# A change to a kernel

A Trainium2 kernel in raw Bass. Each change is traced through the code before it is run; then its result is given, and at the end why.

## The inputs

From the reference program:

~~~python
D_MODEL = 1024
BATCH = 1
SEQ = 256
DEPTH = 2
CHUNK = 64
N_MIXERS = 3
ROPE_THETA = 500000.0
EPS = 1e-6
NEG = -1e30
SWA_HEADS = 16
SWA_KV_HEADS = 2
SWA_HEAD_DIM = 64
SWA_WINDOW = 128
SWA_WINDOW_CHUNKS = SWA_WINDOW // CHUNK
SWA_ROT_DIM = SWA_HEAD_DIM // 4
SWA_QKV_DIM = (SWA_HEADS + 2 * SWA_KV_HEADS) * SWA_HEAD_DIM
SSM_D_INNER = 2 * D_MODEL
SSM_HEAD_DIM = 64
SSM_HEADS = SSM_D_INNER // SSM_HEAD_DIM
SSM_GROUPS = 8
SSM_STATE = 128
SSM_CONV = 4
SSM_BLOCK = CHUNK
SSM_CONV_DIM = SSM_D_INNER + 2 * SSM_GROUPS * SSM_STATE
SSM_IN_DIM = SSM_D_INNER + SSM_CONV_DIM + SSM_HEADS
MLA_HEADS = 16
MLA_Q_RANK = 768
MLA_KV_RANK = 256
MLA_NOPE_DIM = 64
MLA_ROPE_DIM = 32
MLA_V_DIM = 64
MLA_Q_BLOCK = 128
MLA_DOWN_DIM = MLA_Q_RANK + MLA_KV_RANK + MLA_ROPE_DIM
D_FF = 3584
N_EXPERTS = 8
TOP_K = 2
kernel_name = 'hybrid_swa_ssd_mla_moe_trunk'
~~~

The reference program's inputs, by name, type and shape:

~~~text
x: float32 [1, 256, 1024]
positions: int32 [1, 256]
ln_mix: float32 [2, 1024]
ln_ffn: float32 [2, 1024]
ln_final: float32 [1024]
swa_w_qkv: float32 [1, 1024, 1280]
swa_b_qkv: float32 [1, 1280]
swa_sinks: float32 [1, 16]
swa_w_o: float32 [1, 1024, 1024]
ssm_w_in: float32 [1, 1024, 6176]
ssm_conv_w: float32 [1, 4, 4096]
ssm_conv_b: float32 [1, 4096]
ssm_dt_bias: float32 [1, 32]
ssm_a_log: float32 [1, 32]
ssm_d: float32 [1, 32]
ssm_norm: float32 [1, 2048]
ssm_w_out: float32 [1, 2048, 1024]
mla_w_down: float32 [0, 1024, 1056]
mla_q_norm: float32 [0, 768]
mla_kv_norm: float32 [0, 256]
mla_w_uq: float32 [0, 768, 1536]
mla_w_ukv: float32 [0, 256, 2048]
mla_w_o: float32 [0, 1024, 1024]
ffn_w_gu: float32 [1, 1024, 7168]
ffn_w_down: float32 [1, 3584, 1024]
moe_w_router: float32 [1, 1024, 8]
moe_w_gu: float32 [1, 8, 1024, 7168]
moe_w_down: float32 [1, 8, 3584, 1024]
~~~

## The kernel

This version passes the check below. Parts that the changes do not touch are left out, as marked.

~~~python
import math
from contextlib import ExitStack
import numpy as np
import concourse.bass as bass
from concourse import mybir
ALU = mybir.AluOpType
ACT = mybir.ActivationFunctionType
F32 = mybir.dt.float32
F32R = mybir.dt.float32r
I32 = mybir.dt.int32
AXX = mybir.AxisListType.X
P = 128
T = 256
TT = T // P
D = 1024
KD = D // P
EPS = 1e-6
CH = 64
HEADS, KV, HD = 16, 2, 64
PAIRS = HEADS // 2
QKV = (HEADS + 2 * KV) * HD
ROT = HD // 4
NF = ROT // 2
THETA = 500000.0
FF = 3584
KF = FF // P
NJ = FF // 512
DI = 2 * D
KI = DI // P
G, REP, N = 8, 4, 128
SH = G * REP
CONV = 4
CT = (DI + 2 * G * N) // P
E = 8
RING = 6
SPLIT = 3
SLOT = 2048
LAYER_CHUNKS = 6 * NJ
def build(nc, x, positions, ln_mix, ln_ffn, ln_final, swa_w_qkv, swa_b_qkv, swa_sinks, swa_w_o,
          ssm_w_in, ssm_conv_w, ssm_conv_b, ssm_dt_bias, ssm_a_log, ssm_d, ssm_norm, ssm_w_out,
          ffn_w_gu, ffn_w_down, moe_w_router, moe_w_gu, moe_w_down, out):
    ctx = ExitStack()
    def sb(name, shape, dt=F32):
        return ctx.enter_context(nc.sbuf_tensor(name, shape, dt))
    def sem(name):
        return ctx.enter_context(nc.semaphore(name))
    with ctx:
        def block_of(w, k0, k, a, n):
            return w.rearrange("(k p) n -> p k n", p=P)[:, k0:k0 + k, a:a + n]
        def halves(w, a, n):
            return [[(block_of(w, k0, 4, a, n), 4, 0, n)] for k0 in (0, 4)]
        B0, C0 = DI + DI, DI + DI + G * N
# ... lines 53 to 73 left out
        GR0, SO0, MOE0 = Z0 + 8, Z0 + 8 + 2 * G, Z0 + 8 + 2 * G + KI // 2
        assert len(stream) == MOE0 and MOE0 % RING == 0 and LAYER_CHUNKS % RING == 0
        ring = sb("ring", [P, RING, SLOT])
        w_hi = sb("w_hi", [P, SPLIT, SLOT], F32R)
        w_lo = sb("w_lo", [P, SPLIT, SLOT], F32R)
        slot_loaded = [sem(f"slot_loaded{r}") for r in range(RING)]
        hi_ready = sem("hi_ready")
        lo_ready = sem("lo_ready")
        chunk_used = sem("chunk_used")
        def loads_until(n):
            return sum(16 * len(stream[m]) for m in range(n % RING, n + 1, RING))
        slot_base = [loads_until(MOE0 - RING + r) for r in range(RING)]
        def chunk(n, w):
            return tuple(v[:, n % SPLIT, 0:SLOT // w * w].rearrange("p (k n) -> p k n", n=w)
                         for v in (w_hi, w_lo))
# ... lines 89 to 93 left out
        ident = sb("ident", [P, P])
# ... lines 95 to 98 left out
        jlt = sb("jlt", [P, E, E])
# ... lines 100 to 102 left out
        sinks_in = sb("sinks_in", [P, HEADS])
        sinks = sb("sinks", [P, HEADS])
        dtb = sb("dtb", [P, SH])
        alog = sb("alog", [P, SH])
        dsk = sb("dsk", [P, SH])
        dtw = sb("dtw", [P, KD, SH])
        rw = sb("rw", [P, KD, E])
        pos_i = sb("pos_i", [P, TT], I32)
# ... lines 111 to 119 left out
        def phase(**shapes):
            with ExitStack() as held:
                return [held.enter_context(nc.sbuf_tensor(name, [P, *s[0]], s[1]))[:] for name, s in shapes.items()]
# ... lines 123 to 127 left out
        brow = prob[:].rearrange("p a b c -> p (a b c)")[:, 0:QKV]
        rtmp = pT[:].rearrange("p a b -> p (a b)")[:, 0:4 * (HEADS + KV) * NF]
        vecs = pT[:, 8]
        cwr = pT[:, 9]
# ... lines 132 to 138 left out
        m_sg, m_hh, m_hT_hi, m_hT_lo, xgT_hi, xgT_lo, sel, gsel, gselT, yg, gfin, cmp8 = phase(
            m_sg=((1, 512), F32), m_hh=((1, 512), F32), m_hT_hi=((KF, P), F32R), m_hT_lo=((KF, P), F32R),
            xgT_hi=((KD, P), F32R), xgT_lo=((KD, P), F32R), sel=((TT, P), F32), gsel=((TT, P), F32),
            gselT=((TT, P), F32), yg=((D,), F32), gfin=((D,), F32), cmp8=((2, TT, E * E), F32))
        bank = [ctx.enter_context(nc.psum_tensor(f"bank{i}", [P, 512], F32)) for i in range(8)]
        def place_of(head):
            return (head % 2) * PAIRS + head // 2
        x_loaded, pos_loaded, vec_loaded, bc_loaded, bias_loaded, dtw_loaded = map(
            sem, ("x_loaded", "pos_loaded", "vec_loaded", "bc_loaded", "bias_loaded", "dtw_loaded"))
# ... lines 148 to 170 left out
        gain_loaded = sem("gain_loaded")
        hT_his, hT_los, o_los, f_This, c_yTg, c_yThi, m_This, m_xghi = map(
            sem, ("hT_his", "hT_los", "o_los", "f_This", "c_yTg", "c_yThi", "m_This", "m_xghi"))
        block = ctx.enter_context(nc.Block())
        @block.sync
        def _(sp):
            for n, pieces in enumerate(stream):
                if n >= RING:
                    sp.wait_ge(lo_ready, n - RING + 1)
                for src, k, a, w in pieces:
                    width = sum(p[3] for p in pieces)
                    dst = ring[:, n % RING, 0:k * width].rearrange("p (k n) -> p k n", n=width)
                    sp.dma_start(dst[:, :, a:a + w], src).then_inc(slot_loaded[n % RING], 16)
            sp.wait_ge(r_passes, 1)
            passes = sp.value_load(passes_i[0:1, 0:1], min_val=E, max_val=2 * E)
            with sp.Fori(0, passes, E) as first:
                with sp.Fori(0, E) as e:
                    for c in range(LAYER_CHUNKS):
                        sp.wait_ge(lo_ready, (first + e) * LAYER_CHUNKS + (MOE0 + c - RING + 1))
                        if c < 4 * NJ:
                            src = block_of(moe_w_gu[0, e], (c % 2) * 4, 4, (c // 2 % 2) * FF + (c // 4) * 512, 512)
                        else:
                            src = block_of(moe_w_down[0, e], 2 * (c - 4 * NJ), 2, 0, D)
                        dst = ring[:, c % RING, :].rearrange("p (k n) -> p k n", n=512 if c < 4 * NJ else D)
                        sp.dma_start(dst, src).then_inc(slot_loaded[c % RING], 16)
            sp.wait_ge(out_ready, TT)
            sp.dma_start(out[0].rearrange("(t p) d -> p t d", p=P), xs[:]).then_inc(out_stored, 16)
            sp.wait_ge(out_stored, 16)
        @block.gpsimd
        def _(pool_e):
            pool_e.memset(ident[:], 0.0)
            pool_e.memset(tri[:], 1.0)
            pool_e.memset(tri_lt[:], 1.0)
            pool_e.memset(ones[:], 1.0)
            pool_e.memset(jlt[:], 1.0)
            for i in range(NF):
                pool_e.memset(invf[:, i:i + 1], float(np.float32(THETA ** (-2.0 * i / ROT))))
            pool_e.iota(places[:], [[1, P]], base=0, channel_multiplier=0,
                        allow_small_or_imprecise_dtypes=True)
            pool_e.drain()
            pool_e.affine_select(out=ident[:], in_=ident[:], compare_op=ALU.not_equal, fill=1.0, base=0,
                                 pattern=[[-1, P]], channel_multiplier=1)
            pool_e.affine_select(out=tri[:], in_=tri[:], compare_op=ALU.is_ge, fill=0.0, base=0,
                                 pattern=[[1, P]], channel_multiplier=-1)
            pool_e.affine_select(out=tri_lt[:], in_=tri_lt[:], compare_op=ALU.is_ge, fill=0.0, base=-1,
                                 pattern=[[1, P]], channel_multiplier=-1)
            pool_e.affine_select(out=jlt[:], in_=jlt[:], compare_op=ALU.is_ge, fill=0.0, base=-1,
                                 pattern=[[1, E], [-1, E]], channel_multiplier=0)
            pool_e.drain()
            pool_e.memset(flag[:], 0.0).then_inc(const_ready, 1)
        @block.scalar
        def _(act):
            act.dma_start(h[:], x[0].rearrange("(t p) d -> p t d", p=P)).then_inc(x_loaded, 16)
            act.dma_start(vecs[0:16, :], ln_mix.rearrange("l (k p) -> (l k) p", p=P)).then_inc(vec_loaded, 16)
            act.dma_start(vecs[16:32, :], ln_ffn.rearrange("l (k p) -> (l k) p", p=P)).then_inc(vec_loaded, 16)
            act.dma_start(vecs[32:48, :], ssm_norm.rearrange("l (k p) -> (l k) p", p=P)).then_inc(vec_loaded, 16)
            act.dma_start(vecs[48:80, :], ssm_conv_b.rearrange("l (k p) -> (l k) p", p=P)).then_inc(vec_loaded, 16)
            act.dma_start(cwr[:], ssm_conv_w[0].rearrange("j (k p) -> (j k) p", p=P)).then_inc(vec_loaded, 16)
            for t in range(TT):
                act.dma_start(pos_i[:, t:t + 1], positions[0, t * P:(t + 1) * P].unsqueeze(1)
                              ).then_inc(pos_loaded, 16)
            act.dma_start(brow[0:1, :], swa_b_qkv).then_inc(bias_loaded, 16)
            for dst, src in ((sinks_in, swa_sinks), (dtb, ssm_dt_bias), (alog, ssm_a_log), (dsk, ssm_d)):
                act.dma_start(dst[:], src[0].partition_broadcast(P)).then_inc(bc_loaded, 16)
            act.dma_start(rw[:], moe_w_router[0].rearrange("(k p) e -> p k e", p=P)).then_inc(bc_loaded, 16)
            def norm(q, ready, at_least):
                act.wait_ge(ready, at_least)
                for t in range(TT):
                    act.activation(xs[:, t, :], h[:, t, :], ACT.Square,
                                   accum_out=st[:, q, t:t + 1]).then_inc(sq_done, 1)
                act.wait_ge(var_done, q + 1)
                act.activation(st[:, q, 4:6], st[:, q, 2:4], ACT.Sqrt).then_inc(sqrt_done, 1)
            act.dma_start(dtw[:], block_of(ssm_w_in[0], 0, KD, C0 + G * N, SH)).then_inc(dtw_loaded, 16)
            split = [0]
            def ahead(n):
                while split[0] <= min(n, MOE0 - 1):
                    m = split[0]
                    act.wait_ge(slot_loaded[m % RING], loads_until(m))
                    if m >= SPLIT:
                        act.wait_ge(chunk_used, m - SPLIT + 1)
                    w = sum(p[3] * p[1] for p in stream[m])
                    act.activation(w_hi[:, m % SPLIT, 0:w], ring[:, m % RING, 0:w], ACT.Copy).then_inc(hi_ready, 1)
                    split[0] += 1
            def norm_hi(q):
                for i in range(4):
                    act.wait_ge(hT_done, 4 * q + i + 1)
                    part = (slice(None), slice((i % 2) * 4, (i % 2) * 4 + 4), slice((i // 2) * P, (i // 2 + 1) * P))
                    act.activation(hT_hi[part], hT[part], ACT.Copy).then_inc(hT_his, 1)
            norm(0, x_loaded, 16)
            ahead(1)
# ... lines 261 to 263 left out
            for n, w in enumerate((512, 512, 256)):
                for t in range(TT):
                    ahead(QKV0 + 2 * n + 3)
                    act.wait_ge(*((qkv_mm, n + 1), (chunk_used, QKV0 + 2 * n + 2))[t])
                    act.activation(qkv[:, t, 512 * n:512 * n + w], bank[3 * t + n][:, 0:w],
                                   ACT.Copy).then_inc(qkv_sb, 1)
            for t in range(TT):
                for i in range(3):
# ... lines 272 to 274 left out
                    act.activation(dst, bank[3 * t + i][:, 0:w * P].rearrange("p (a b) -> p a b", b=P),
                                   ACT.Copy).then_inc(qkT_sb, 1)
            for t in range(TT):
                act.wait_ge(sm_sub, t + 1)
                act.activation(prob[:, t], prob[:, t], ACT.Exp)
                act.activation(sm[:, t, 2], sm[:, t, 2], ACT.Exp).then_inc(sm_exp, 1)
            for t in range(TT):
                if t == 1:
                    act.wait_ge(o_mm, 1)
                for i in range(4):
                    act.wait_ge(pT_mm, 4 * t + i + 1)
                    act.activation(pT[:, 4 * i:4 * i + 4, :], bank[4 * t + i][:].rearrange("p (a b) -> p a b", b=P),
                                   ACT.Copy).then_inc(pT_sb, 1)
                act.wait_ge(o_mm, t + 1)
                for i in range(2):
                    act.activation(oT_hi[:, 4 * i:4 * i + 4, t * P:(t + 1) * P],
                                   bank[2 * t + i][:].rearrange("p (a b) -> p a b", b=P),
                                   ACT.Copy).then_inc(o_sb, 1)
            ahead(WO0 + 5)
            norm(1, h_done, 4)
# ... lines 295 to 322 left out
            for n in range(4):
                for t in range(TT):
                    i = 2 * n + t
                    ahead(Z0 + 2 * n + 3)
                    act.wait_ge(*((c_z, n + 1), (chunk_used, Z0 + 2 * n + 2))[t])
                    act.activation(z[:, t, 512 * n:512 * (n + 1)], bank[i % 4][:], ACT.Silu).then_inc(c_zs, 1)
            act.wait_ge(c_pad, 1)
            for s in range(G + 1):
                if s < G:
                    for i in range(2):
                        ahead(GR0 + 2 * s + 3)
                        act.wait_ge(*((c_proj, s + 1), (chunk_used, GR0 + 2 * s + 2))[i])
                        if s >= 1:
                            act.wait_ge(c_conv, s)
                        act.activation(U[:, 2 * i:2 * i + 2, 3:], bank[i][:].rearrange("p (a b) -> p a b", b=T),
                                       ACT.Copy).then_inc(c_u, 1)
                    act.wait_ge(c_conv, s + 1)
                    if s >= 1:
# ... lines 341 to 352 left out
            for i in range(8):
                act.wait_ge(c_yTg, i + 1)
                act.activation(yT_hi[:, 4 * (i % 4):4 * (i % 4) + 4, (i // 4) * P:(i // 4 + 1) * P],
                               yT[:, i % 2].rearrange("p (a b) -> p a b", b=P), ACT.Copy).then_inc(c_yThi, 1)
            ahead(MOE0 - 1)
            norm(3, h_done, 12)
            act.dma_start(gfin, ln_final.partition_broadcast(P)).then_inc(gain_loaded, 16)
            act.wait_ge(r_max, 1)
            act.activation(rt[:, 2], rt[:, 1], ACT.Exp).then_inc(r_exp, 1)
            act.wait_ge(r_passes, 1)
            passes = act.value_load(passes_i[0:1, 0:1], min_val=E, max_val=2 * E)
            def gathered(at):
                for k in range(KD):
                    if k % 4 == 0:
                        act.wait_ge(m_gath, at * 2 + (k // 4 + 1))
                    ins = act.activation(xgT_hi[:, k], bank[6 + k // 4][:, (k % 4) * P:(k % 4 + 1) * P], ACT.Copy,
                                         scale=vT[:, 24 + k:25 + k])
                ins.then_inc(m_xghi, 1)
            gathered(0)
            act.sem_inc(m_silu, 1)
            with act.Fori(0, passes) as it:
                def ahead_e(a, b):
                    for c in range(a, min(b, LAYER_CHUNKS)):
                        act.wait_ge(slot_loaded[c % RING], it * (LAYER_CHUNKS // RING * 16)
                                    + (slot_base[c % RING] + 16 * (c // RING + 1)))
                        act.wait_ge(chunk_used, it * LAYER_CHUNKS + (MOE0 + c - SPLIT + 1))
                        act.activation(w_hi[:, c % SPLIT], ring[:, c % RING], ACT.Copy).then_inc(hi_ready, 1)
                for j in range(NJ):
                    ahead_e(4 * j, 4 * j + 4)
                    act.wait_ge(chunk_used, it * LAYER_CHUNKS + (MOE0 + 4 * j + 2))
                    act.wait_ge(m_h, it * NJ + (1 + j))
                    act.activation(m_sg[:, 0], bank[0][:], ACT.Silu).then_inc(m_silu, 1)
                    if j >= 1:
                        act.wait_ge(m_T, it * NJ + (1 + j))
                        act.activation(m_hT_hi[:, 4 * (j - 1):4 * j, :],
                                       bank[4 + (j - 1) % 2][:].rearrange("p (a b) -> p a b", b=P),
                                       ACT.Copy).then_inc(m_This, 1)
                ahead_e(4 * NJ, 4 * NJ + 1)
                gathered(it + 1)
                ahead_e(4 * NJ + 1, 6 * NJ - 1)
                act.wait_ge(m_T, it * NJ + (1 + NJ))
                act.activation(m_hT_hi[:, KF - 4:KF, :], bank[4 + (NJ - 1) % 2][:].rearrange("p (a b) -> p a b", b=P),
                               ACT.Copy).then_inc(m_This, 1)
                ahead_e(6 * NJ - 1, 6 * NJ)
                for i in range(2):
                    act.wait_ge(*((m_y, it + 1), (chunk_used, it * LAYER_CHUNKS + (MOE0 + LAYER_CHUNKS)))[i])
                    act.activation(yg[:, 512 * i:512 * (i + 1)], bank[2 + i][:], ACT.Copy).then_inc(m_ysb, 1)
            act.wait_ge(var_done, 5)
            act.activation(st[:, 4, 4:6], st[:, 4, 2:4], ACT.Sqrt).then_inc(sqrt_done, 1)
        @block.tensor
        def _(pe):
            def product(o, stat, mov, start, stop):
                pe.matmul(o, stat[0], mov[0], start=start, stop=False)
                pe.matmul(o, stat[0], mov[1], start=False, stop=False)
                return pe.matmul(o, stat[1], mov[0], start=False, stop=stop)
            def part(pair, *at):
                return tuple(v[(slice(None), *at)] for v in pair)
            def have(n):
                pe.wait_ge(lo_ready, n + 1)
            hTs = (hT_hi, hT_lo)
            pe.wait_ge(const_ready, 1)
            pe.wait_ge(vec_loaded, 5 * 16)
            pe.transpose(bank[0][:, 0:80], vecs[0:80, :], ident[0:80, 0:80])
            pe.transpose(bank[0][:, P:2 * P], cwr[:], ident[:]).then_inc(vec_T, 1)
            def norm_T(q):
                for t in range(TT):
                    pe.wait_ge(xs_done, 2 * q + t + 1)
                    for k in range(KD):
                        ins = pe.transpose(bank[4 + 2 * t + k // 4][:, (k % 4) * P:(k % 4 + 1) * P],
                                           xs[:, t, k * P:(k + 1) * P], ident[:])
                        if k % 4 == 3:
                            ins.then_inc(xT_mm, 1)
            norm_T(0)
            pe.wait_ge(bias_loaded, 16)
            pe.wait_ge(vec_sb, 1)
            pe.wait_ge(hT_los, 4)
            for n, w in enumerate((512, 512, 256)):
# ... lines 430 to 432 left out
                for half in range(2):
                    have(QKV0 + 2 * n + half)
                    wv = part(chunk(QKV0 + 2 * n + half, w), slice(0, 4))
                    for t in range(TT):
# ... lines 437 to 440 left out
                        if t == 1 or half == 1:
                            ins.then_inc((qkv_mm, chunk_used)[t], 1)
            for t in range(TT):
                pe.wait_ge(rope_done, t + 1)
# ... lines 445 to 485 left out
            def times_1024(n, stat, outs, done):
                for half in range(2):
                    have(n + half)
                    wv = chunk(n + half, 512)
                    for t in range(TT):
                        for k in range(4):
                            ins = product(outs[t], part(stat, 4 * half + k, slice(t * P, (t + 1) * P)),
                                          part(wv, k), half == 0 and k == 0, half == 1 and k == 3)
                        if t == 1 or half == 1:
                            ins.then_inc((done, chunk_used)[t], 1)
# ... lines 496 to 500 left out
            def f_transposes(j):
                for b in range(TT):
                    pe.wait_ge(f_h, 2 * j + b + 1)
                    if j >= 1:
                        pe.wait_ge(f_Tsb, 2 * (j - 1) + b + 1)
                    for a in range(4):
                        ins = pe.transpose(bank[4 + b][:, a * P:(a + 1) * P], f_hh[:, b, a * P:(a + 1) * P],
                                           ident[:])
                    ins.then_inc(f_T, 1)
# ... lines 510 to 517 left out
            def times_rows(n, stat, k_tiles):
                for c in range(k_tiles // 2):
                    have(n + c)
                    wv = chunk(n + c, D)
                    for k in range(2):
                        for t in range(TT):
                            for i in range(2):
                                ins = product(bank[2 * t + i][:], part(stat, 2 * c + k, slice(t * P, (t + 1) * P)),
                                              part(wv, k, slice(512 * i, 512 * (i + 1))), c == 0 and k == 0,
                                              c == k_tiles // 2 - 1 and k == 1)
                    ins.then_inc(chunk_used, 1)
# ... lines 529 to 549 left out
            for s in range(G + 2):
# ... lines 551 to 579 left out
                if 0 <= g < G:
# ... lines 581 to 597 left out
                    pe.matmul(bank[3][:, T:T + P], XC[:, 2, P:T], XC[:, 3, P:T], start=True,
                              stop=True).then_inc(c_cb, 1)
            for t in range(TT):
                pe.wait_ge(c_yn, t + 1)
# ... lines 602 to 613 left out
            pe.wait_ge(hT_done, 16)
            pe.wait_ge(bc_loaded, 5 * 16)
            for t in range(TT):
                for k in range(KD):
# ... lines 618 to 625 left out
            pe.matmul(bank[1][:, 2 * E:3 * E], ones[:], chosen[:, 0, :], start=True, stop=False)
            pe.matmul(bank[1][:, 2 * E:3 * E], ones[:], chosen[:, 1, :], start=False, stop=True).then_inc(r_cnt, 1)
            pe.wait_ge(r_passes, 1)
            passes = pe.value_load(passes_i[0:1, 0:1], min_val=E, max_val=2 * E)
            def gather(at):
                pe.wait_ge(m_S, at + 2)
                if not isinstance(at, int):
                    pe.wait_ge(m_add, at * 2 + 1)
                for k in range(KD):
                    for t in range(TT):
                        ins = pe.matmul(bank[6 + k // 4][:, (k % 4) * P:(k % 4 + 1) * P],
                                        xs[:, t, k * P:(k + 1) * P], sel[:, t], start=(t == 0), stop=(t == 1))
                    if k % 4 == 3:
                        ins.then_inc(m_gath, 1)
            pe.sem_inc(m_T, 1)
            pe.sem_inc(m_gt, 1)
            gather(-1)
            with pe.Fori(0, passes) as it:
                def have_e(c):
                    pe.wait_ge(lo_ready, it * LAYER_CHUNKS + (MOE0 + c + 1))
                def m_transposes(j):
                    pe.wait_ge(m_h, it * NJ + (1 + j + 1))
                    pe.wait_ge(m_Tsb, it * NJ + (1 + max(j - 1, 0)))
                    for a in range(4):
                        ins = pe.transpose(bank[4 + j % 2][:, a * P:(a + 1) * P], m_hh[:, 0, a * P:(a + 1) * P],
                                           ident[:])
                    ins.then_inc(m_T, 1)
                pe.wait_ge(m_xg, it + 1)
                for j in range(NJ):
                    for gu in range(2):
                        pe.wait_ge((m_silu, m_h)[gu], it * NJ + (1 + j))
                        if j == 0 and gu == 0:
                            pe.wait_ge(m_gtsb, it + 1)
                        for half in range(2):
                            c = 4 * j + 2 * gu + half
                            have_e(c)
                            wv = chunk(c, 512)
                            for k in range(4):
                                ins = product(bank[gu][:], part((xgT_hi, xgT_lo), 4 * half + k), part(wv, k),
                                              half == 0 and k == 0, half == 1 and k == 3)
                            ins.then_inc(chunk_used, 1)
                        if gu == 0 and j >= 1:
                            m_transposes(j - 1)
                gather(it)
                for c in range(2 * NJ):
                    if c == 2 * NJ - 2:
                        m_transposes(NJ - 1)
                    have_e(4 * NJ + c)
                    wv = chunk(4 * NJ + c, D)
                    pe.wait_ge(m_Tsb, it * NJ + (1 + c // 2 + 1))
                    for k in range(2):
                        for i in range(2):
                            ins = product(bank[2 + i][:], part((m_hT_hi, m_hT_lo), 2 * c + k),
                                          part(wv, k, slice(512 * i, 512 * (i + 1))), c == 0 and k == 0,
                                          c == 2 * NJ - 1 and k == 1)
                            if c == 2 * NJ - 1 and k == 1 and i == 0:
                                ins.then_inc(m_y, 1)
                    ins.then_inc(chunk_used, 1)
                pe.wait_ge(m_gs, it + 1)
                pe.wait_ge(m_silu, it * NJ + (1 + NJ))
                for t in range(TT):
                    ins = pe.transpose(bank[0][:, t * P:(t + 1) * P], gsel[:, t], ident[:])
                ins.then_inc(m_gt, 1)
                pe.wait_ge(m_gtsb, it + 2)
                pe.wait_ge(m_ysb, it * 2 + 2)
                pe.wait_ge(m_xg, it + 2)
                for t in range(TT):
                    for i in range(2):
                        ins = pe.matmul(bank[(6, 2)[t] + i][:], gselT[:, t], yg[:, 512 * i:512 * (i + 1)],
                                        start=True, stop=True)
                    ins.then_inc(m_comb, 1)
        @block.vector
        def _(dve):
            def root(q, n, src, var, rooted, v_inc, rooted_at):
                s, v, r, i, u = (src[:, 2 * a:2 * a + 2] for a in (0, 1, 2, 3, 0))
                dve.tensor_scalar(v, s, 1.0 / n, EPS, ALU.mult, ALU.add).then_inc(var, v_inc)
                dve.wait_ge(rooted, rooted_at)
                dve.reciprocal(i, r)
                dve.drain()
                dve.tensor_tensor(u, i, i, ALU.mult)
                dve.drain()
                dve.tensor_tensor(u, u, v, ALU.mult)
                dve.drain()
                dve.tensor_scalar(u, u, -0.5, 1.5, ALU.mult, ALU.add)
                dve.drain()
                dve.tensor_tensor(i, i, u, ALU.mult)
                dve.drain()
                return i
            def norm(q, gain_at):
                dve.wait_ge(sq_done, 2 * q + 2)
                i = root(q, D, st[:, q], var_done, sqrt_done, 1, q + 1)
                for t in range(TT):
                    dve.tensor_scalar(xs[:, t, :], h[:, t, :], i[:, t:t + 1], None, ALU.mult).then_inc(xs_done, 1)
                for t in range(TT):
                    for k in (0, 4):
                        dve.wait_ge(xT_mm, 4 * q + 2 * t + k // 4 + 1)
                        dve.tensor_tensor(hT[:, k:k + 4, t * P:(t + 1) * P],
                                          bank[4 + 2 * t + k // 4][:].rearrange("p (a b) -> p a b", b=P),
                                          vT[:, gain_at + k:gain_at + k + 4].unsqueeze(2).to_broadcast([P, 4, P]),
                                          ALU.mult).then_inc(hT_done, 1)
                        if q < 3 and (t, k) != (0, 0):
                            norm_lo(q, 2 * t + k // 4 - 1)
                if q < 3:
                    norm_lo(q, 3)
            def norm_lo(q, i):
                dve.wait_ge(hT_his, 4 * q + i + 1)
                part = (slice(None), slice((i % 2) * 4, (i % 2) * 4 + 4), slice((i // 2) * P, (i // 2 + 1) * P))
                dve.tensor_tensor(hT_lo[part], hT[part], hT_hi[part].bitcast(F32), ALU.subtract).then_inc(hT_los, 1)
            split = [0]
            def ahead(n):
                while split[0] <= min(n, MOE0 - 1):
                    m = split[0]
                    dve.wait_ge(hi_ready, m + 1)
                    w = sum(p[3] * p[1] for p in stream[m])
                    dve.tensor_tensor(w_lo[:, m % SPLIT, 0:w], ring[:, m % RING, 0:w],
                                      w_hi[:, m % SPLIT, 0:w].bitcast(F32), ALU.subtract).then_inc(lo_ready, 1)
                    split[0] += 1
            dve.wait_ge(vec_T, 1)
            dve.tensor_copy(vT[:, 0:80], bank[0][:, 0:80])
            dve.tensor_copy(cwT[:].rearrange("p a b -> p (a b)"), bank[0][:, P:2 * P]).then_inc(vec_sb, 1)
            dve.wait_ge(pos_loaded, 32)
            dve.wait_ge(const_ready, 1)
            posf = rt[:, 0, 0:TT]
# ... lines 749 to 840 left out
            def f_lo(j):
                for b in range(TT):
                    dve.wait_ge(f_This, 2 * j + b + 1)
                    part = (slice(None), slice(4 * j, 4 * j + 4), slice(b * P, (b + 1) * P))
                    dve.tensor_tensor(f_hT_lo[part], bank[4 + b][:].rearrange("p (a b) -> p a b", b=P),
                                      f_hT_hi[part].bitcast(F32), ALU.subtract).then_inc(f_Tsb, 1)
# ... lines 847 to 972 left out
            def y_lo(i):
                dve.wait_ge(c_yThi, i + 1)
                part = (slice(None), slice(4 * (i % 4), 4 * (i % 4) + 4), slice((i // 4) * P, (i // 4 + 1) * P))
                dve.tensor_tensor(yT_lo[part], yT[:, i % 2].rearrange("p (a b) -> p a b", b=P),
                                  yT_hi[part].bitcast(F32), ALU.subtract).then_inc(c_yTsb, 1)
            for i in range(8):
                b = i % 4
# ... lines 980 to 989 left out
            ahead(MOE0 - 1)
            dve.wait_ge(chunk_used, SO0 + KI // 2)
            for t in range(TT):
                for i in range(2):
                    hh = h[:, t, 512 * i:512 * (i + 1)]
                    dve.tensor_tensor(hh, hh, bank[2 * t + i][:], ALU.add).then_inc(h_done, 1)
            norm(3, 24)
            r2 = [rt[:, i] for i in range(16)]
            r3 = [rt[:, i].rearrange("p (t e) -> p t e", t=TT) for i in range(16)]
            dve.wait_ge(r_logit, 1)
            dve.tensor_copy(r2[0], bank[0][:, 0:TT * E])
            dve.drain()
            dve.tensor_reduce(rt[:, 7, 0:TT], r3[0], AXX, ALU.max)
            for t in range(TT):
                c = [cmp8[:, i, t].rearrange("p (e j) -> p e j", e=E) for i in range(2)]
                lj = r3[0][:, t].unsqueeze(1).to_broadcast([P, E, E])
                le = r3[0][:, t].unsqueeze(2).to_broadcast([P, E, E])
                dve.tensor_tensor(c[0], lj, le, ALU.is_gt)
                dve.tensor_tensor(c[1], lj, le, ALU.is_equal)
                dve.drain()
                dve.tensor_tensor(c[1], c[1], jlt[:], ALU.mult)
                dve.drain()
                dve.tensor_tensor(c[0], c[0], c[1], ALU.add)
                dve.drain()
                dve.tensor_reduce(r3[3][:, t], c[0], AXX, ALU.add)
            dve.drain()
            dve.tensor_scalar(r2[5], r2[3], 1.5, None, ALU.is_lt).then_inc(r_sel, 1)
            dve.tensor_tensor(r3[1], r3[0], rt[:, 7, 0:TT].unsqueeze(2).to_broadcast([P, TT, E]),
                              ALU.subtract).then_inc(r_max, 1)
            dve.drain()
            dve.wait_ge(r_exp, 1)
# ... lines 1021 to 1040 left out
            dve.tensor_scalar(place17[:, :, E:2 * E], r3[6], -1.0 - P, None, ALU.add)
            dve.tensor_scalar(passes_i[:], rt[:, 9, 1:2], float(E), None, ALU.add).then_inc(r_passes, 1)
            dve.drain()
            dve.wait_ge(r_passes, 1)
            passes = dve.value_load(passes_i[0:1, 0:1], min_val=E, max_val=2 * E)
            for t in range(TT):
                ins = dve.tensor_scalar(sel[:, t], places[:], place17[:, t, 0:1], None, ALU.is_equal)
            ins.then_inc(m_S, 1)
            dve.sem_inc(m_add, 1)
            dve.sem_inc(m_h, 1)
            dve.sem_inc(m_gtsb, 1)
            dve.sem_inc(m_Tsb, 1)
            def gathered_lo(at):
                dve.wait_ge(m_xghi, at + 1)
                for k in range(KD):
                    ins = dve.scalar_tensor_tensor(xgT_lo[:, k], bank[6 + k // 4][:, (k % 4) * P:(k % 4 + 1) * P],
                                                   vT[:, 24 + k:25 + k], xgT_hi[:, k].bitcast(F32), ALU.mult,
                                                   ALU.subtract)
                ins.then_inc(m_xg, 1)
            gathered_lo(0)
            with dve.Fori(0, passes) as it:
                def ahead_e(a, b):
                    for c in range(a, b):
                        dve.wait_ge(hi_ready, it * LAYER_CHUNKS + (MOE0 + c + 1))
                        dve.tensor_tensor(w_lo[:, c % SPLIT], ring[:, c % RING], w_hi[:, c % SPLIT].bitcast(F32),
                                          ALU.subtract).then_inc(lo_ready, 1)
                def m_lo(j):
                    dve.wait_ge(m_This, it * NJ + (j + 1))
                    dve.tensor_tensor(m_hT_lo[:, 4 * j:4 * j + 4, :],
                                      bank[4 + j % 2][:].rearrange("p (a b) -> p a b", b=P),
                                      m_hT_hi[:, 4 * j:4 * j + 4, :].bitcast(F32), ALU.subtract).then_inc(m_Tsb, 1)
                ahead_e(0, 2)
                dve.wait_ge(m_gath, it * 2 + 2)
                for t in range(TT):
                    ins = dve.tensor_scalar(sel[:, t], places[:], place17[:, t, bass.ds(it + 1, 1)], None,
                                            ALU.is_equal)
                ins.then_inc(m_S, 1)
                dve.wait_ge(m_gt, it + 1)
                for t in range(TT):
                    ins = dve.tensor_scalar(gsel[:, t], places[:], place17[:, t, bass.ds(it, 1)],
                                            gate17[:, t, bass.ds(it, 1)], ALU.is_equal, ALU.mult)
                ins.then_inc(m_gs, 1)
                for j in range(NJ):
                    ahead_e(4 * j + 2, 4 * j + 4)
                    if j >= 1:
                        m_lo(j - 1)
                    ahead_e(4 * j + 4, 4 * j + 6 if j < NJ - 1 else 4 * j + 5)
                    dve.wait_ge(chunk_used, it * LAYER_CHUNKS + (MOE0 + 4 * j + 4))
                    dve.wait_ge(m_silu, it * NJ + (1 + j + 1))
                    dve.wait_ge(m_T, it * NJ + (1 + j))
                    dve.tensor_tensor(m_hh[:, 0], m_sg[:, 0], bank[1][:], ALU.mult).then_inc(m_h, 1)
                gathered_lo(it + 1)
                ahead_e(4 * NJ + 1, 6 * NJ - 1)
                m_lo(NJ - 1)
                ahead_e(6 * NJ - 1, 6 * NJ)
                dve.wait_ge(m_gt, it + 2)
                dve.tensor_copy(gselT[:].rearrange("p a b -> p (a b)"), bank[0][:, 0:T]).then_inc(m_gtsb, 1)
                for t in range(TT):
                    dve.wait_ge(m_comb, it * 2 + (t + 1))
                    for i in range(2):
                        hh = h[:, t, 512 * i:512 * (i + 1)]
                        ins = dve.tensor_tensor(hh, hh, bank[(6, 2)[t] + i][:], ALU.add)
                    ins.then_inc(m_add, 1)
                dve.drain()
            dve.drain()
            for t in range(TT):
                dve.scalar_tensor_tensor(xs[:, t], h[:, t], 1.0, h[:, t], ALU.mult, ALU.mult,
                                         accum_out=st[:, 4, t:t + 1])
            dve.drain()
            i = root(4, D, st[:, 4], var_done, sqrt_done, 1, 5)
# ... lines 1111 to 1114 left out
_INS = ["x", "positions", "ln_mix", "ln_ffn", "ln_final", "swa_w_qkv", "swa_b_qkv", "swa_sinks", "swa_w_o",
        "ssm_w_in", "ssm_conv_w", "ssm_conv_b", "ssm_dt_bias", "ssm_a_log", "ssm_d", "ssm_norm", "ssm_w_out",
        "ffn_w_gu", "ffn_w_down", "moe_w_router", "moe_w_gu", "moe_w_down"]
def kernel(**inputs):
# ... lines 1119 to 1122 left out
    for name in _INS:
        a = np.ascontiguousarray(inputs[name])
        arrays[name + "_in"] = a
        args[name] = nc.dram_tensor(name + "_in", a.shape, mybir.dt.from_np(a.dtype), kind="ExternalInput").ap()
    args["out"] = nc.dram_tensor("out", (1, T, D), F32, kind="ExternalOutput").ap()
# ... lines 1128 to 1131 left out
~~~

## The check

Each version is built for the chip and then run in the instruction-level simulator with its race detector on. The run must end, and the outputs must be finite and agree with the reference within bounds. A version can fail by a data race, a semaphore race, a deadlock, NaN or inf, wrong values, a read of memory that it has not written, or a refusal by the build. The simulator fills memory that was never written with NaN and refuses most reads of bytes that still belong to an earlier tile.

## Change 1, to the kernel above

~~~diff
--- before.py
+++ after.py
@@ -34,6 +34,7 @@
 E = 8
 RING = 6
 SPLIT = 3
+AHEAD = 2
 SLOT = 2048
 LAYER_CHUNKS = 6 * NJ
 def build(nc, x, positions, ln_mix, ln_ffn, ln_final, swa_w_qkv, swa_b_qkv, swa_sinks, swa_w_o,
@@ -174,7 +175,16 @@
         block = ctx.enter_context(nc.Block())
         @block.sync
         def _(sp):
+            for a, src in ((0, ln_mix), (16, ln_ffn), (32, ssm_norm), (48, ssm_conv_b)):
+                rows = src.rearrange("l (k p) -> (l k) p", p=P)
+                sp.dma_start(vecs[a:a + rows.shape[0], :], rows).then_inc(vec_loaded, 16)
+            sp.dma_start(cwr, ssm_conv_w[0].rearrange("j (k p) -> (j k) p", p=P)).then_inc(vec_loaded, 16)
+            for t in range(TT):
+                sp.dma_start(pos_i[:, t:t + 1], positions[0, t * P:(t + 1) * P].unsqueeze(1)
+                             ).then_inc(pos_loaded, 16)
             for n, pieces in enumerate(stream):
+                if n == 2:
+                    sp.dma_start(brow[0:1, :], swa_b_qkv).then_inc(bias_loaded, 16)
                 if n >= RING:
                     sp.wait_ge(lo_ready, n - RING + 1)
                 for src, k, a, w in pieces:
@@ -193,6 +203,10 @@
                             src = block_of(moe_w_down[0, e], 2 * (c - 4 * NJ), 2, 0, D)
                         dst = ring[:, c % RING, :].rearrange("p (k n) -> p k n", n=512 if c < 4 * NJ else D)
                         sp.dma_start(dst, src).then_inc(slot_loaded[c % RING], 16)
+            for c in range(AHEAD):
+                sp.wait_ge(lo_ready, passes * LAYER_CHUNKS + (MOE0 + c - RING + 1))
+                sp.dma_start(ring[:, c % RING, :].rearrange("p (k n) -> p k n", n=512),
+                             block_of(moe_w_gu[0, 0], 4 * c, 4, 0, 512)).then_inc(slot_loaded[c % RING], 16)
             sp.wait_ge(out_ready, TT)
             sp.dma_start(out[0].rearrange("(t p) d -> p t d", p=P), xs[:]).then_inc(out_stored, 16)
             sp.wait_ge(out_stored, 16)
@@ -218,21 +232,13 @@
                                  pattern=[[1, E], [-1, E]], channel_multiplier=0)
             pool_e.drain()
             pool_e.memset(flag[:], 0.0).then_inc(const_ready, 1)
+            for dst, src in ((sinks_in, swa_sinks), (dtb, ssm_dt_bias), (alog, ssm_a_log), (dsk, ssm_d)):
+                pool_e.dma_start(dst[:], src[0].partition_broadcast(P)).then_inc(bc_loaded, 16)
+            pool_e.dma_start(rw[:], moe_w_router[0].rearrange("(k p) e -> p k e", p=P)).then_inc(bc_loaded, 16)
+            pool_e.dma_start(dtw[:], block_of(ssm_w_in[0], 0, KD, C0 + G * N, SH)).then_inc(dtw_loaded, 16)
         @block.scalar
         def _(act):
             act.dma_start(h[:], x[0].rearrange("(t p) d -> p t d", p=P)).then_inc(x_loaded, 16)
-            act.dma_start(vecs[0:16, :], ln_mix.rearrange("l (k p) -> (l k) p", p=P)).then_inc(vec_loaded, 16)
-            act.dma_start(vecs[16:32, :], ln_ffn.rearrange("l (k p) -> (l k) p", p=P)).then_inc(vec_loaded, 16)
-            act.dma_start(vecs[32:48, :], ssm_norm.rearrange("l (k p) -> (l k) p", p=P)).then_inc(vec_loaded, 16)
-            act.dma_start(vecs[48:80, :], ssm_conv_b.rearrange("l (k p) -> (l k) p", p=P)).then_inc(vec_loaded, 16)
-            act.dma_start(cwr[:], ssm_conv_w[0].rearrange("j (k p) -> (j k) p", p=P)).then_inc(vec_loaded, 16)
-            for t in range(TT):
-                act.dma_start(pos_i[:, t:t + 1], positions[0, t * P:(t + 1) * P].unsqueeze(1)
-                              ).then_inc(pos_loaded, 16)
-            act.dma_start(brow[0:1, :], swa_b_qkv).then_inc(bias_loaded, 16)
-            for dst, src in ((sinks_in, swa_sinks), (dtb, ssm_dt_bias), (alog, ssm_a_log), (dsk, ssm_d)):
-                act.dma_start(dst[:], src[0].partition_broadcast(P)).then_inc(bc_loaded, 16)
-            act.dma_start(rw[:], moe_w_router[0].rearrange("(k p) e -> p k e", p=P)).then_inc(bc_loaded, 16)
             def norm(q, ready, at_least):
                 act.wait_ge(ready, at_least)
                 for t in range(TT):
@@ -240,7 +246,6 @@
                                    accum_out=st[:, q, t:t + 1]).then_inc(sq_done, 1)
                 act.wait_ge(var_done, q + 1)
                 act.activation(st[:, q, 4:6], st[:, q, 2:4], ACT.Sqrt).then_inc(sqrt_done, 1)
-            act.dma_start(dtw[:], block_of(ssm_w_in[0], 0, KD, C0 + G * N, SH)).then_inc(dtw_loaded, 16)
             split = [0]
             def ahead(n):
                 while split[0] <= min(n, MOE0 - 1):
@@ -370,15 +375,16 @@
                 ins.then_inc(m_xghi, 1)
             gathered(0)
             act.sem_inc(m_silu, 1)
+            def ahead_e(at, a, b):
+                for c in range(a, min(b, LAYER_CHUNKS)):
+                    act.wait_ge(slot_loaded[c % RING], at * (LAYER_CHUNKS // RING * 16)
+                                + (slot_base[c % RING] + 16 * (c // RING + 1)))
+                    act.wait_ge(chunk_used, at * LAYER_CHUNKS + (MOE0 + c - SPLIT + 1))
+                    act.activation(w_hi[:, c % SPLIT], ring[:, c % RING], ACT.Copy).then_inc(hi_ready, 1)
+            ahead_e(0, 0, AHEAD)
             with act.Fori(0, passes) as it:
-                def ahead_e(a, b):
-                    for c in range(a, min(b, LAYER_CHUNKS)):
-                        act.wait_ge(slot_loaded[c % RING], it * (LAYER_CHUNKS // RING * 16)
-                                    + (slot_base[c % RING] + 16 * (c // RING + 1)))
-                        act.wait_ge(chunk_used, it * LAYER_CHUNKS + (MOE0 + c - SPLIT + 1))
-                        act.activation(w_hi[:, c % SPLIT], ring[:, c % RING], ACT.Copy).then_inc(hi_ready, 1)
                 for j in range(NJ):
-                    ahead_e(4 * j, 4 * j + 4)
+                    ahead_e(it, max(4 * j, AHEAD), 4 * j + 4)
                     act.wait_ge(chunk_used, it * LAYER_CHUNKS + (MOE0 + 4 * j + 2))
                     act.wait_ge(m_h, it * NJ + (1 + j))
                     act.activation(m_sg[:, 0], bank[0][:], ACT.Silu).then_inc(m_silu, 1)
@@ -387,13 +393,14 @@
                         act.activation(m_hT_hi[:, 4 * (j - 1):4 * j, :],
                                        bank[4 + (j - 1) % 2][:].rearrange("p (a b) -> p a b", b=P),
                                        ACT.Copy).then_inc(m_This, 1)
-                ahead_e(4 * NJ, 4 * NJ + 1)
+                ahead_e(it, 4 * NJ, 4 * NJ + 1)
                 gathered(it + 1)
-                ahead_e(4 * NJ + 1, 6 * NJ - 1)
+                ahead_e(it, 4 * NJ + 1, 6 * NJ - 1)
                 act.wait_ge(m_T, it * NJ + (1 + NJ))
                 act.activation(m_hT_hi[:, KF - 4:KF, :], bank[4 + (NJ - 1) % 2][:].rearrange("p (a b) -> p a b", b=P),
                                ACT.Copy).then_inc(m_This, 1)
-                ahead_e(6 * NJ - 1, 6 * NJ)
+                ahead_e(it, 6 * NJ - 1, 6 * NJ)
+                ahead_e(it + 1, 0, AHEAD)
                 for i in range(2):
                     act.wait_ge(*((m_y, it + 1), (chunk_used, it * LAYER_CHUNKS + (MOE0 + LAYER_CHUNKS)))[i])
                     act.activation(yg[:, 512 * i:512 * (i + 1)], bank[2 + i][:], ACT.Copy).then_inc(m_ysb, 1)
@@ -640,6 +647,14 @@
             pe.sem_inc(m_T, 1)
             pe.sem_inc(m_gt, 1)
             gather(-1)
+            def combine(at):
+                pe.wait_ge(m_gtsb, at + 1)
+                pe.wait_ge(m_ysb, at * 2 + 2)
+                for t in range(TT):
+                    for i in range(2):
+                        ins = pe.matmul(bank[(6, 2)[t] + i][:], gselT[:, t], yg[:, 512 * i:512 * (i + 1)],
+                                        start=True, stop=True)
+                    ins.then_inc(m_comb, 1)
             with pe.Fori(0, passes) as it:
                 def have_e(c):
                     pe.wait_ge(lo_ready, it * LAYER_CHUNKS + (MOE0 + c + 1))
@@ -664,12 +679,18 @@
                                 ins = product(bank[gu][:], part((xgT_hi, xgT_lo), 4 * half + k), part(wv, k),
                                               half == 0 and k == 0, half == 1 and k == 3)
                             ins.then_inc(chunk_used, 1)
-                        if gu == 0 and j >= 1:
-                            m_transposes(j - 1)
+                        if gu == 0:
+                            m_transposes(j - 1) if j >= 1 else combine(it)
                 gather(it)
+                pe.wait_ge(m_add, it * 2 + 2)
                 for c in range(2 * NJ):
                     if c == 2 * NJ - 2:
                         m_transposes(NJ - 1)
+                        pe.wait_ge(m_gs, it + 1)
+                        pe.wait_ge(m_silu, it * NJ + (1 + NJ))
+                        for t in range(TT):
+                            ins = pe.transpose(bank[0][:, t * P:(t + 1) * P], gsel[:, t], ident[:])
+                        ins.then_inc(m_gt, 1)
                     have_e(4 * NJ + c)
                     wv = chunk(4 * NJ + c, D)
                     pe.wait_ge(m_Tsb, it * NJ + (1 + c // 2 + 1))
@@ -681,19 +702,7 @@
                             if c == 2 * NJ - 1 and k == 1 and i == 0:
                                 ins.then_inc(m_y, 1)
                     ins.then_inc(chunk_used, 1)
-                pe.wait_ge(m_gs, it + 1)
-                pe.wait_ge(m_silu, it * NJ + (1 + NJ))
-                for t in range(TT):
-                    ins = pe.transpose(bank[0][:, t * P:(t + 1) * P], gsel[:, t], ident[:])
-                ins.then_inc(m_gt, 1)
-                pe.wait_ge(m_gtsb, it + 2)
-                pe.wait_ge(m_ysb, it * 2 + 2)
-                pe.wait_ge(m_xg, it + 2)
-                for t in range(TT):
-                    for i in range(2):
-                        ins = pe.matmul(bank[(6, 2)[t] + i][:], gselT[:, t], yg[:, 512 * i:512 * (i + 1)],
-                                        start=True, stop=True)
-                    ins.then_inc(m_comb, 1)
+            combine(passes)
         @block.vector
         def _(dve):
             def root(q, n, src, var, rooted, v_inc, rooted_at):
@@ -1000,18 +1009,17 @@
             dve.tensor_copy(r2[0], bank[0][:, 0:TT * E])
             dve.drain()
             dve.tensor_reduce(rt[:, 7, 0:TT], r3[0], AXX, ALU.max)
-            for t in range(TT):
-                c = [cmp8[:, i, t].rearrange("p (e j) -> p e j", e=E) for i in range(2)]
-                lj = r3[0][:, t].unsqueeze(1).to_broadcast([P, E, E])
-                le = r3[0][:, t].unsqueeze(2).to_broadcast([P, E, E])
-                dve.tensor_tensor(c[0], lj, le, ALU.is_gt)
-                dve.tensor_tensor(c[1], lj, le, ALU.is_equal)
-                dve.drain()
-                dve.tensor_tensor(c[1], c[1], jlt[:], ALU.mult)
-                dve.drain()
-                dve.tensor_tensor(c[0], c[0], c[1], ALU.add)
-                dve.drain()
-                dve.tensor_reduce(r3[3][:, t], c[0], AXX, ALU.add)
+            c = [cmp8[:, i].rearrange("p t (e j) -> p t e j", e=E) for i in range(2)]
+            lj = r3[0].unsqueeze(2).to_broadcast([P, TT, E, E])
+            le = r3[0].unsqueeze(3).to_broadcast([P, TT, E, E])
+            dve.tensor_tensor(c[0], lj, le, ALU.is_gt)
+            dve.tensor_tensor(c[1], lj, le, ALU.is_equal)
+            dve.drain()
+            dve.tensor_tensor(c[1], c[1], jlt[:].unsqueeze(1).to_broadcast([P, TT, E, E]), ALU.mult)
+            dve.drain()
+            dve.tensor_tensor(c[0], c[0], c[1], ALU.add)
+            dve.drain()
+            dve.tensor_reduce(r3[3], c[0], AXX, ALU.add)
             dve.drain()
             dve.tensor_scalar(r2[5], r2[3], 1.5, None, ALU.is_lt).then_inc(r_sel, 1)
             dve.tensor_tensor(r3[1], r3[0], rt[:, 7, 0:TT].unsqueeze(2).to_broadcast([P, TT, E]),
@@ -1046,9 +1054,10 @@
             for t in range(TT):
                 ins = dve.tensor_scalar(sel[:, t], places[:], place17[:, t, 0:1], None, ALU.is_equal)
             ins.then_inc(m_S, 1)
-            dve.sem_inc(m_add, 1)
             dve.sem_inc(m_h, 1)
-            dve.sem_inc(m_gtsb, 1)
+            dve.memset(gselT, 0.0).then_inc(m_gtsb, 1)
+            for i in range(2):
+                dve.memset(yg[:, 512 * i:512 * (i + 1)], 0.0).then_inc(m_ysb, 1)
             dve.sem_inc(m_Tsb, 1)
             def gathered_lo(at):
                 dve.wait_ge(m_xghi, at + 1)
@@ -1058,18 +1067,32 @@
                                                    ALU.subtract)
                 ins.then_inc(m_xg, 1)
             gathered_lo(0)
+            def ahead_e(at, a, b):
+                for c in range(a, b):
+                    dve.wait_ge(hi_ready, at * LAYER_CHUNKS + (MOE0 + c + 1))
+                    dve.tensor_tensor(w_lo[:, c % SPLIT], ring[:, c % RING], w_hi[:, c % SPLIT].bitcast(F32),
+                                      ALU.subtract).then_inc(lo_ready, 1)
+            def add(at):
+                for t in range(TT):
+                    dve.wait_ge(m_comb, at * 2 + (t + 1))
+                    for i in range(2):
+                        hh = h[:, t, 512 * i:512 * (i + 1)]
+                        ins = dve.tensor_tensor(hh, hh, bank[(6, 2)[t] + i][:], ALU.add)
+                    ins.then_inc(m_add, 1)
+            ahead_e(0, 0, AHEAD)
             with dve.Fori(0, passes) as it:
-                def ahead_e(a, b):
-                    for c in range(a, b):
-                        dve.wait_ge(hi_ready, it * LAYER_CHUNKS + (MOE0 + c + 1))
-                        dve.tensor_tensor(w_lo[:, c % SPLIT], ring[:, c % RING], w_hi[:, c % SPLIT].bitcast(F32),
-                                          ALU.subtract).then_inc(lo_ready, 1)
                 def m_lo(j):
                     dve.wait_ge(m_This, it * NJ + (j + 1))
                     dve.tensor_tensor(m_hT_lo[:, 4 * j:4 * j + 4, :],
                                       bank[4 + j % 2][:].rearrange("p (a b) -> p a b", b=P),
                                       m_hT_hi[:, 4 * j:4 * j + 4, :].bitcast(F32), ALU.subtract).then_inc(m_Tsb, 1)
-                ahead_e(0, 2)
+                ahead_e(it, AHEAD, 4)
+                def m_lo(j):
+                    dve.wait_ge(m_This, it * NJ + (j + 1))
+                    dve.tensor_tensor(m_hT_lo[:, 4 * j:4 * j + 4, :],
+                                      bank[4 + j % 2][:].rearrange("p (a b) -> p a b", b=P),
+                                      m_hT_hi[:, 4 * j:4 * j + 4, :].bitcast(F32), ALU.subtract).then_inc(m_Tsb, 1)
+                ahead_e(it, AHEAD, 4)
                 dve.wait_ge(m_gath, it * 2 + 2)
                 for t in range(TT):
                     ins = dve.tensor_scalar(sel[:, t], places[:], place17[:, t, bass.ds(it + 1, 1)], None,
@@ -1081,27 +1104,25 @@
                                             gate17[:, t, bass.ds(it, 1)], ALU.is_equal, ALU.mult)
                 ins.then_inc(m_gs, 1)
                 for j in range(NJ):
-                    ahead_e(4 * j + 2, 4 * j + 4)
-                    if j >= 1:
+                    if j == 0:
+                        add(it)
+                    else:
+                        ahead_e(it, 4 * j + 2, 4 * j + 4)
                         m_lo(j - 1)
-                    ahead_e(4 * j + 4, 4 * j + 6 if j < NJ - 1 else 4 * j + 5)
+                    ahead_e(it, 4 * j + 4, 4 * j + 6 if j < NJ - 1 else 4 * j + 5)
                     dve.wait_ge(chunk_used, it * LAYER_CHUNKS + (MOE0 + 4 * j + 4))
                     dve.wait_ge(m_silu, it * NJ + (1 + j + 1))
                     dve.wait_ge(m_T, it * NJ + (1 + j))
                     dve.tensor_tensor(m_hh[:, 0], m_sg[:, 0], bank[1][:], ALU.mult).then_inc(m_h, 1)
                 gathered_lo(it + 1)
-                ahead_e(4 * NJ + 1, 6 * NJ - 1)
+                ahead_e(it, 4 * NJ + 1, 6 * NJ - 1)
                 m_lo(NJ - 1)
-                ahead_e(6 * NJ - 1, 6 * NJ)
+                ahead_e(it, 6 * NJ - 1, 6 * NJ)
                 dve.wait_ge(m_gt, it + 2)
                 dve.tensor_copy(gselT[:].rearrange("p a b -> p (a b)"), bank[0][:, 0:T]).then_inc(m_gtsb, 1)
-                for t in range(TT):
-                    dve.wait_ge(m_comb, it * 2 + (t + 1))
-                    for i in range(2):
-                        hh = h[:, t, 512 * i:512 * (i + 1)]
-                        ins = dve.tensor_tensor(hh, hh, bank[(6, 2)[t] + i][:], ALU.add)
-                    ins.then_inc(m_add, 1)
-                dve.drain()
+                ahead_e(it + 1, 0, AHEAD)
+            dve.drain()
+            add(passes)
             dve.drain()
             for t in range(TT):
                 dve.scalar_tensor_tensor(xs[:, t], h[:, t], 1.0, h[:, t], ALU.mult, ALU.mult,
~~~

### Trace

1. Hunks in order.
 - Constant `AHEAD = 2`.
 - SP: takes over the `vecs`, `cwr`, `pos_i` and `brow` loads (`vec_loaded`, `pos_loaded`, `bias_loaded`). After the expert loops it loads two more chunks into ring slots 0 and 1.
 - GpSimd: takes over the `bc_loaded` and `dtw_loaded` loads. ACT loses all of these.
 - ACT: `ahead_e(at, a, b)` is hoisted. Chunks 0 and 1 of the next trip are split at the end of each trip (`w_hi`, `hi_ready`).
 - PE: `combine(at)` moves to the next trip after the first `gu == 0` product (banks 6, 7, 2, 3; `m_comb`). The `gsel` transposes move before the last two down chunks (bank 0, `m_gt`). A wait on `m_add` is added, and `combine(passes)` follows the loop.
 - DVE router: two per-t compare groups become one (`cmp8`, `rt`).
 - DVE start: `gselT` and `yg` are zeroed (`m_gtsb`, `m_ysb`), and the `m_add` seed is gone.
 - DVE loop: `ahead_e` and `add` are hoisted. The top of the loop now holds `def m_lo` and `ahead_e(it, AHEAD, 4)`, each twice. `add` moves to j = 0, and next-trip chunks 0 and 1 come at the end.

2. Moved loads. `vec_loaded` still totals 5*16, `pos_loaded` 32, `bias_loaded` 16, `bc_loaded` 5*16. Destinations are the same, each semaphore has one issuing engine, and the readers wait for the full totals. These copies neither cast nor transpose, so SP and GpSimd may issue them. `brow` at n == 2 has no wait ahead of it, since waits start at n = RING. Closed.

3. Router compare. `c[0]` is [P, 2, 8, 8], a partition plus three free dims. The Trainium skill gives `tensor_tensor` three 3-D patterns, which fits. `r3[0].unsqueeze(2)` supplies j and `unsqueeze(3)` supplies e, as before. `jlt` is broadcast over t, and the reduce gives [P, 2, 8]. Drains stay between dependents. The values are unchanged.

4. Combine in trip 0. Does it read unwritten memory? `dve.memset(gselT, 0.0).then_inc(m_gtsb, 1)` and two `yg` memsets give `m_gtsb` = 1 and `m_ysb` = 2. `combine(0)` waits for 1 and 2, so it multiplies zeros by zeros and `add(0)` adds 0. Could ACT's later `m_ysb` increments meet that first wait? ACT copies `yg` only after `m_y` >= 1, which PE raises after `combine(0)`; so no.

5. Banks and counts of the moved combine. At trip `it`, PE has passed `m_xg >= it + 1`, so `gathered_lo(it)` has read banks 6 and 7. `m_ysb >= 2*it + 2` means ACT has read banks 2 and 3. `gather(it)` waits `m_add >= 2*it + 1`, which without the seed is reached when `add(it)` finishes t = 0 (banks 6, 7). The down products wait for 2*it + 2 (banks 2, 3). At the end, `combine(passes)` needs `m_gtsb` = passes + 1 and `m_ysb` = 2*passes + 2, both reached. The last `gathered_lo` precedes the DVE `gselT` copy that raises `m_gtsb`. Bank 0 is guarded by `m_silu` before the transposes and by `m_gtsb` before the next gate product. These hold.

6. Prefetch across trips. ACT's chunk 0 of trip it+1 waits `chunk_used >= (it+1)*42 + MOE0 - 2`, that is, chunk 39 used; chunk 1 waits for chunk 40. PE reaches both without `yg`. The `gsel` transposes come before chunk 40, so DVE's `m_gt` wait does not form a cycle. SP's two extra loads feed the final prefetch. No hang is visible here.

7. DVE's chunk count per trip. Intended: 0–1 beforehand, 2–3 at the top, 4–5 at j = 0, 6–7 then 8–9 at j = 1, and so on up to 41, then 0–1 of the next trip: 42 increments per trip. Do the printed lines give that? The new text is `ahead_e(it, AHEAD, 4)`, `def m_lo(j):` again, then `ahead_e(it, AHEAD, 4)` again. Redefining `m_lo` is harmless. The second call emits real instructions: chunks 2 and 3 are subtracted twice, so `lo_ready` rises by 44 per trip. ACT emits 42 `hi_ready` increments.

8. Values in trip 0. Before the loop `lo_ready` = MOE0 + 2. The first call writes `w_lo` slot 2 (MOE0 + 3), then slot 0 for chunk 3 after `hi_ready >= MOE0 + 4` (MOE0 + 4). The second call's waits, MOE0 + 3 and MOE0 + 4, are already met. It writes slot 2 again (MOE0 + 5) and slot 0 again (MOE0 + 6).

9. Is the rewrite of slot 2 ordered with PE? For chunk 2, `have_e(2)` waits `lo_ready >= MOE0 + 3`, which the first write meets. PE then reads `w_lo[:, 2]` through `wv`. The second DVE write waits on nothing that follows this read; its strongest predecessor is chunk 0 used, through ACT's chunk 3 wait. Nor does PE wait on the second write. The two accesses are unordered. The same holds for slot 0 and chunk 3 with `have_e(3)` at MOE0 + 4.

10. Does the excess reach further? `have_e(4)` waits for MOE0 + 5, now supplied by the repeat of chunk 2. PE's chunk 4 also waits `m_silu >= 2`, which ACT raises after `m_h >= 1` and bank 0. DVE writes chunk 4's `w_lo` slot 1 only after `add(0)`, and nothing else orders that write before PE's read. SP also refills ring slot 2 with chunk 8 at `lo_ready >= MOE0 + 3`, while the repeated subtraction may still read chunk 2 there. By trip 1 the surplus is 2 on entry. The values could go wrong too, but only through these unordered accesses.

11. Could a semaphore race or a hang come first? Only DVE increments `lo_ready`, in its own order, and the surplus makes waits pass early, so nothing blocks before trip 0's chunk 2. Step 9 is met first and does not depend on the schedule, since the ordering edge is absent. The forecast is a data race in the first expert trip on `w_lo` (and on `ring`), caused by the repeated `ahead_e(it, AHEAD, 4)`. Wrong values rank behind it.

Verdict before the run: it fails with a data race (chance of passing: 3 in 100).

### Result

The version failed with a data race.

~~~text
RaceCondition: Single-core race (core 0)
READ(ring) without proper synchronization with prior op WRITE(ring) that updates slot_loaded2 to 352, but this READ only waited on slot_loaded2 >= 336. The prior op is SDMA packets on HWDGE queue of SP (qSPDynamicHW) engines 0,1,2,3,4,5,6,7,8,9,10,11,12,13,14,15 (#132 on engine 0).
Prior Instruction I-349 :  SP DMACopy out=[dt.float32@ring_set+4096:[[12288, 128], [512, 4], [1, 512]], R64[SP_bcreg0_lo:SP_bcreg0_hi]] in=[dt.float32@moe_w_gu_in_set:R[SP_tmp_347][[7168, 128], [917504, 4], [1, 512]], R64[SP_bcreg0_lo:SP_bcreg0_hi]] queue=qSPDynamicHW mode=Copy oob_is_err=True cce_op=AluOpType.bypass single_packet=False ant_dge_precooked=True  update:S[slot_loaded2]+=16
Current Instruction I-6743 : DVE TensorTensor wait:S[hi_ready]>=R[DVE_tmp_6734] out=[dt.float32r@w_lo_set+4096:[[6144, 128], [1, 2048]]] in=[dt.float32@ring_set+4096:[[12288, 128], [1, 2048]], dt.float32@w_hi_set+4096:[[6144, 128], [1, 2048]]] op=AluOpType.subtract  update:S[lo_ready]++1
~~~

## Trying a fix

Steps 7 and 10 found this: SP's refill of `ring` slot 2 (I-349, offset 4096, `slot_loaded2` to 352) races DVE's repeated subtraction I-6743, which is covered only to 336. One `ahead_e(it, AHEAD, 4)` must remain; the repeated `m_lo` goes with it.

~~~diff
--- before.py
+++ after.py
@@ -1088,10 +1088,4 @@
                                       m_hT_hi[:, 4 * j:4 * j + 4, :].bitcast(F32), ALU.subtract).then_inc(m_Tsb, 1)
                 ahead_e(it, AHEAD, 4)
-                def m_lo(j):
-                    dve.wait_ge(m_This, it * NJ + (j + 1))
-                    dve.tensor_tensor(m_hT_lo[:, 4 * j:4 * j + 4, :],
-                                      bank[4 + j % 2][:].rearrange("p (a b) -> p a b", b=P),
-                                      m_hT_hi[:, 4 * j:4 * j + 4, :].bitcast(F32), ALU.subtract).then_inc(m_Tsb, 1)
-                ahead_e(it, AHEAD, 4)
                 dve.wait_ge(m_gath, it * 2 + 2)
                 for t in range(TT):
~~~

Each trip then raises `lo_ready` 42 times, matching `hi_ready` and `LAYER_CHUNKS`, so each ring refill and each PE read follows the single subtraction of its chunk. No new order or space is added. The remaining risk is a second fault hidden so far, in the moved `combine`, the prefetch over the loop edge or the shared `m_ysb`; their counts and waits close on paper, so a pass is likely. Chance of passing: 88 in 100.

The patched version passed the check.

The patched version passed, so the run bears out the count of 42. It was not run on a chip. Removing the repeat cures the fault: the surplus increments and the second reads and writes are gone, with no wait added and none of the change's overlap given up. The message does not tell the two `ahead_e` calls apart, but in trip 0 the counts do: SP loads chunk 8 into slot 2 only at `lo_ready >= MOE0 + 3`, and the first subtraction of chunk 2 makes that increment after its own read, so only the repeat can meet the load. No run tested the duplicate `m_lo` alone; it is inert.

## Why change 1 failed

The deciding rule is in the code. SP refills a ring slot on `lo_ready`, counted with `- RING + 1`, so each chunk may raise it once, after its last ring read. Before the change one `ahead_e` call per chunk kept that. A chip could be harmed too: the same counts let the load replace bytes before the repeat reads them, and let PE read `w_lo` early. Not run on a chip.

The trace in hindsight. The forecast was right. Step 7 decided it; step 10 named the ring pair that fits the message.

Step 11, "Step 9 is met first", is false as to the report: the checker stopped on SP's `ring` write and DVE's read, not on `w_lo`.

Step 5, "means ACT has read banks 2 and 3", is false at it = 0: that count of 2 comes from DVE's two `yg` memsets. DVE's own earlier reads of banks 2 and 3 in the `h` addition precede them.

The pass of the patched version settles, for the simulator, the doubts of steps 2 to 6 on moved loads, compare shapes, combine and prefetch. The further faults of steps 9 and 10 all stem from the repeat, so it has none of them.

To carry over. When loop code is moved or hoisted, recount each semaphore's increments per trip against the stride in its waits. A repeated producer block both rereads a released buffer and releases later ones early.
